# A change to a kernel

A Trainium2 kernel in raw Bass. Each change is traced through the code before it is run; then its result is given, and at the end why.

## The inputs

From the reference program:

~~~python
D_MODEL = 1024
BATCH = 1
SEQ = 1024
DEPTH = 2
DEC_BATCH = 8
DEC_SEQ = 8
PAST_LEN = 1024
PAGE_SIZE = 128
N_EVEN = (DEPTH + 1) // 2
N_ODD = DEPTH // 2
PLE_DIM = 256
D_FF = 4 * D_MODEL
HG_WIDTH = D_MODEL // 2
HG_HEADS = 4
HG_DK = HG_WIDTH // HG_HEADS
HG_DV = HG_DK
HG_CHUNK = 64
DA_WIDTH = D_MODEL - HG_WIDTH
DA_HEADS = 4
DA_DV = DA_WIDTH // DA_HEADS
DA_DH = DA_DV // 2
DA_QK = DA_HEADS * 2 * DA_DH
Q_BLOCK = 128
IN_SPLITS = [HG_WIDTH, 2 * HG_WIDTH, 3 * HG_WIDTH, 4 * HG_WIDTH,
             4 * HG_WIDTH + DA_QK, 4 * HG_WIDTH + 2 * DA_QK]
IN_COLS = 4 * HG_WIDTH + 2 * DA_QK + DA_WIDTH
RW_HEAD = 64
RW_HEADS = D_MODEL // RW_HEAD
RW_DECAY_LORA = 64
RW_A_LORA = 64
RW_V_LORA = 32
RW_GATE_LORA = 160
ALPHA = (2.0 * DEPTH) ** 0.25
BETA = (8.0 * DEPTH) ** -0.25
LN_EPS = 1e-5
RMS_EPS = 1e-6
GN_EPS = 64e-5
F_MIN = 1e-30
NEG_BIG = -1e30
kernel_name = 'hybrid_hgrn2_diffattn_rwkv7_step'
~~~

The reference program's inputs, by name, type and shape:

~~~text
x_prompt: float32 [1, 1024, 1024]
x_sample: float32 [8, 8, 1024]
cache_k: float32 [1, 80, 128, 4, 2, 64]
cache_v: float32 [1, 80, 128, 4, 128]
state_hgrn: float32 [1, 8, 4, 128, 128]
state_wkv: float32 [1, 8, 16, 64, 64]
state_shift: float32 [1, 8, 1024]
page_table: int32 [8, 8]
p_prompt: float32 [2, 1, 1024, 256]
p_sample: float32 [2, 8, 8, 256]
w_in_even: float32 [1, 1024, 3584]
w_out_even: float32 [1, 1024, 1024]
hg_lb_logits: float32 [1, 512]
hg_norm_g: float32 [1, 128]
da_lam_q1: float32 [1, 64]
da_lam_k1: float32 [1, 64]
da_lam_q2: float32 [1, 64]
da_lam_k2: float32 [1, 64]
da_norm_g: float32 [1, 128]
rw_mix: float32 [1, 6, 1024]
rw_w_r: float32 [1, 1024, 1024]
rw_w_k: float32 [1, 1024, 1024]
rw_w_v: float32 [1, 1024, 1024]
rw_w_o: float32 [1, 1024, 1024]
rw_w0: float32 [1, 1024]
rw_w1: float32 [1, 1024, 64]
rw_w2: float32 [1, 64, 1024]
rw_a0: float32 [1, 1024]
rw_a1: float32 [1, 1024, 64]
rw_a2: float32 [1, 64, 1024]
rw_v0: float32 [0, 1024]
rw_v1: float32 [0, 1024, 32]
rw_v2: float32 [0, 32, 1024]
rw_g1: float32 [1, 1024, 160]
rw_g2: float32 [1, 160, 1024]
rw_k_k: float32 [1, 1024]
rw_k_a: float32 [1, 1024]
rw_r_k: float32 [1, 16, 64]
rw_lnx_g: float32 [1, 1024]
rw_lnx_b: float32 [1, 1024]
ln1_g: float32 [2, 1024]
ln1_b: float32 [2, 1024]
ln2_g: float32 [2, 1024]
ln2_b: float32 [2, 1024]
mlp_up: float32 [2, 1024, 4096]
mlp_down: float32 [2, 4096, 1024]
ple_proj: float32 [2, 256, 1024]
ple_gate: float32 [2, 1024, 1024]
~~~

## The kernel

This version passes the check below. Parts that the changes do not touch are left out, as marked.

~~~python
import math
from contextlib import ExitStack
import concourse.bass as bass
from concourse import mybir
F32 = mybir.dt.float32
F32R = mybir.dt.float32r
BF16 = mybir.dt.bfloat16
I32 = mybir.dt.int32
ALU = mybir.AluOpType
ACT = mybir.ActivationFunctionType
AX = mybir.AxisListType
P = 128
D = 1024
KT = D // P
TP = 1024
NSEQ, LSEQ = 8, 8
TS = NSEQ * LSEQ
T = TP + TS
BLKS = TP // P
HEADS = 4
# ... lines 21 to 26 left out
SPANS = [(0, 512), (512, 512), (1024, TS)]
CUTS = [(0, 364), (364, 364), (728, 360)]
SLOTS = 6
BANK = 512
NEG = -1e30
LEVELS = 7
KV_SLOTS = 5
CH = 64
# ... lines 35 to 41 stand in the diff
    "mlp1": (4, 16, 16), "ple1": (4, 4, 4),
}
def before(stage, count):
    total = 0
    for name, sizes in STAGES.items():
        if name == stage:
            return total
        total += count(name, *sizes)
# ... lines 50 to 52 left out
def unit(stage, i, u):
    _, _, per = STAGES[stage]
    slots = SLOTS if stage == "in" else 2
    slot = u % slots
    base = before(stage, lambda s, t, j, n: t * in_slot(s, slot, n))
    return slot, i * in_slot(stage, slot, per) + (base + u // slots)
def job(stage, i, j):
# ... lines 60 to 66 stand in the diff
    base = before(stage, lambda s, t, n, u: 0 if s in ("in", "lora") else t * n)
    return i * per + (base + j)
# ... lines 69 to 85 left out
def trunk_program(nc, a, o):
    with ExitStack() as ctx:
        def sb(name, cols, dt=F32, rows=P):
# ... lines 89 to 91 left out
        xa = sb("xa", KT * T)
# ... lines 93 to 97 left out
        ring = sb("ring", SLOTS * 1024)
        ident = sb("ident", P)
        ones = sb("ones", P)
# ... lines 101 to 114 left out
        ps = ctx.enter_context(nc.psum_tensor("ps", [P, 8 * BANK], F32))
        EPS_LN, EPS_RMS, EPS_GN, TEN_LN2, NLAM, LAMC = (cst[:, n:n + 1] for n in range(6))
        def xs(t, k, lo=0, n=T):
            return t[:, k * T + lo:k * T + lo + n]
        def blocks(t, width=P):
            return t[:, 0:BLKS * width].rearrange("p (n c) -> p n c", c=width)
        def carve(start, sizes, of=None):
            of = big if of is None else of
            got, at = {}, start
            for name, cols in sizes:
                got[name] = of[:, at:at + cols]
                at += cols
            return got
        e = carve(KT * T, [("QH", T), ("GH", T), ("HG", T), ("T1", T),
                           ("FH", T), ("QB", T), ("EB", T), ("ML", LEVELS * T),
# ... lines 130 to 136 stand in the diff
        xin = big[:, 0:9 * D]
        prow = e["SC"][:, 0:256]
        lamv = e["GM"][:, 0:256]
        pl = carve(8 * T, [("ROWS", 9 * PLE)])
# ... lines 141 to 172 left out
        w_land = [sem(f"w_land{s}") for s in range(SLOTS)]
        w_used = [sem(f"w_used{s}") for s in range(SLOTS)]
        job_done = sem("job_done")
        job_free = [sem(f"job_free{q}") for q in range(2)]
        (in_rows, in_x, in_misc, consts, par_tr, par_ok, xt_done, xt_copied, lam_ok,
# ... lines 178 to 181 left out
         srinv, attn_done, kv_used) = (sem(n) for n in (
# ... lines 183 to 210 left out
        def pset(q, lo=0, n=T, r0=0, r1=P):
            return ps[r0:r1, q * 3 * BANK + lo:q * 3 * BANK + lo + n]
# ... lines 213 to 217 left out
        def bank(b, n=BANK, lo=0, r0=0, r1=P):
            return ps[r0:r1, b * BANK + lo:b * BANK + lo + n]
        def group_pair(name, pair):
            g0, g1 = pair
# ... lines 222 to 228 stand in the diff
            eng.wait_ge(hg_stored, 32 * i + 32)
            eng.sem_inc(passed, 1)
# ... lines 231 to 243 left out
        def _(sp):
# ... lines 245 to 248 left out
            for half, rows in ((0, rows0), (1, rows1)):
                at = 0
                for src, n in rows:
                    flat = src.flatten().rearrange("(r c) -> r c", c=P)
                    sp.dma_start(prow[at:at + n, half * P:(half + 1) * P], flat).then_inc(in_rows, 16)
# ... lines 254 to 259 left out
            sp.dma_start(xin[0:TS, BLKS * D:9 * D], a["x_sample"].rearrange("b t c -> (b t) c")).then_inc(in_x, 16)
            def load_unit(stage, i, u, src, kt=KT, width=P):
                slot, used = unit(stage, i, u)
                sp.wait_ge(w_used[slot], used + 1)
                dst = ring[:, slot * 1024:slot * 1024 + kt * width].rearrange("p (k c) -> p k c", c=width)
# ... lines 265 to 274 stand in the diff
                             ).then_inc(s0_land, 16)
            def load_kv(i):
                load_pages(sp, i, 0, kv_land)
# ... lines 278 to 284 stand in the diff
                load_in(i + 1, range(SLOTS, 7))
            load_kv(HEADS - 1)
            def load_square(stage, src):
                with sp.Fori(0, STAGES[stage][0]) as i:
                    for j in range(4):
                        load_unit(stage, i, j, src[:, bass.ds(i * 512 + j * P, P)])
            def load_mlp(layer):
# ... lines 292 to 302 left out
                with sp.Fori(0, 4) as i:
                    for j in range(2):
                        cols = bass.ds(i * 256 + j * P, P)
# ... lines 306 to 350 left out
            for b in range(9):
                n = P if b < BLKS else TS
                dst = o["y_prompt"][0][b * P:(b + 1) * P, :] if b < BLKS else \
                    o["y_sample"].rearrange("b t c -> (b t) c")
                sp.wait_ge(y_rows, b + 1)
                sp.dma_start(dst, yout[0:n, b * D:(b + 1) * D]).then_inc(y_stored, 16)
            sp.wait_ge(y_stored, 9 * 16)
            sp.wait_ge(shift_stored, 2 * 16)
            sp.wait_ge(kv_stored, HEADS * 4 * 16)
            sp.wait_ge(hg_stored, HEADS * 2 * 16)
            sp.wait_ge(wkv_stored, KT * 2 * 16)
        @block.gpsimd
        def _(pool):
# ... lines 364 to 415 left out
            with pool.Fori(0, HEADS) as i:
# ... lines 417 to 423 left out
                for name, t in (("k", e["KO"]), ("v", e["DV"])):
# ... lines 425 to 427 left out
                    pool.dma_start(ds_[:, bass.ds(i * P, P)], t[0:TS, 1024:1152]).then_inc(kv_stored, 16)
# ... lines 429 to 511 left out
        def _(act):
            def f(out, in_, func, **kw):
                return act.activation(out, in_, func, **kw)
            for q in range(2):
                act.drain().then_inc(job_free[q], 1)
# ... lines 517 to 522 left out
            for k in range(KT):
                act.wait_ge(xt_done, k + 1)
                f(xs(xa, k), pset(k % 2), ACT.Copy).then_inc(xt_copied, 1)
            def rsqrt_mean(dst, src, n, eps):
# ... lines 527 to 532 stand in the diff
            act.wait_ge(lam_ok, 1)
# ... lines 534 to 559 stand in the diff
                f(e["T1"], e["T1"], ACT.Exp).then_inc(hg_exp, 1)
                for lv in range(LEVELS):
                    act.wait_ge(hg_pre, i * 10 + 4 + lv)
# ... lines 563 to 587 stand in the diff
                    n = (qb + 1) * P
                    act.wait_ge(nmax_ok, i * 8 + qb + 1)
                    if qb:
                        act.wait_ge(wtr_done, i * 12 + (qb if qb < 5 else 2 * qb - 4))
                    f(e["P0"][:, 0:n], bank(3, n), ACT.Exp, scale=0.125, bias=small[:, 26:27],
                      accum_out=small[:, 28:29])
# ... lines 594 to 599 stand in the diff
                        if g == 0 and qb:
# ... lines 601 to 606 stand in the diff
                        act.wait_ge(sqk_done, i * 16 + 2 * b - 1)
                    f(e["KTS"][:, 0:512], bank(6), ACT.Copy).then_inc(kta_ok, 1)
# ... lines 609 to 614 stand in the diff
                act.drain().then_inc(swt_ok, 1)
# ... lines 616 to 623 stand in the diff
                    f(ln[f"SQ{k}"], xs(src, k), ACT.Square).then_inc(ln_sq, 1)
                split_w(stage, 0, 0)
                if n % 2:
                    split_w(stage, 0, 1, 256)
                    act.wait_ge(pt_tr, n)
                    f(xs(pt_hi, 0), pset(0), ACT.Copy).then_inc(xhi_ok, 1)
                act.wait_ge(ln_var, n + 1)
                rsqrt_mean(ln["RSTD"], pset(1), D, EPS_LN).then_inc(ln_rstd, 1)
                for k in range(KT):
                    act.wait_ge(ln_y, 8 * n + k + 1)
                    f(xs(x_hi if n % 2 == 0 else h_hi, k), xs(xa, k), ACT.Identity,
                      bias=par[:, b + k:b + k + 1]).then_inc(xhi_ok, 1)
                for k in range(KT):
                    act.wait_ge(xlo_ok, split_base(f"norm{n}") + k + 1)
                    f(xs(xa, k), xs(xa, k), ACT.Identity, bias=par[:, b + k:b + k + 1]).then_inc(ln_done, 1)
            def split_w(stage, i, j, cols=1024):
                slot, used = unit(stage, i, j)
                act.wait_ge(w_land[slot], used * 16 + 16)
                act.wait_ge(job_done, job(stage, i, j)[2] - 1)
                f(w_hi[j % 2][:, 0:cols], ring[:, slot * 1024:slot * 1024 + cols], ACT.Copy).then_inc(whi_ok, 1)
            def square(stage, hi, src):
                split_w(stage, 0, 0)
                for k in range(KT):
                    f(xs(hi, k), xs(src, k), ACT.Copy).then_inc(xhi_ok, 1)
                for t in range(1, KT):
                    split_w(stage, t // 4, t % 4)
            def mlp(layer):
                stage = f"mlp{layer}"
                def trip(i, final):
                    for j in range(1, 2 * KT + 1):
# ... lines 654 to 657 left out
                        if j <= KT:
                            t = j - 1
                            q, used, n = job(stage, i, t)
                            act.wait_ge(job_done, n + 1)
# ... lines 662 to 664 left out
                            last.then_inc(job_free[q], 1)
                            act.drain().then_inc(relu_ok, 1)
                            act.wait_ge(hid_ok, i * 8 + (32 * layer + t + 1))
                            f(xs(h_hi, t), hidden, ACT.Copy).then_inc(hhi_ok, 1)
# ... lines 669 to 673 left out
                for t in range(KT):
                    if t + 1 < KT:
                        split_w(stage, (t + 1) // 2, (t + 1) % 2 * 2)
                    q, used, n = job(stage, t // 2, t % 2 * 2)
                    act.wait_ge(job_done, n + 1)
# ... lines 679 to 681 left out
                    last.then_inc(job_free[q], 1)
# ... lines 683 to 685 left out
            act.wait_ge(attn_done, HEADS)
# ... lines 687 to 696 left out
            for j, (dst, src, func) in enumerate((
                    (hid_wa[0:64, :], (0, 64), ACT.Tanh), (hid_wa[64:P, :], (64, P), ACT.Copy),
                    (hid_g1, (0, P), ACT.Sigmoid), (hid_g2[0:32, :], (0, 32), ACT.Sigmoid))):
                q, used, n = job("lora", 0, j)
                act.wait_ge(job_done, n + 1)
                for from_, lo, n in pieces(q, *src):
                    last = f(like(dst[:, lo:lo + n], lo), from_, func)
                last.then_inc(job_free[q], 1)
            act.drain().then_inc(lora_ok, 1)
            act.wait_ge(shift_stored, 32)
            def evacuate(m, name, i, j):
                q, used, n = job(name, i, j)
                act.wait_ge(job_done, n + 1)
# ... lines 710 to 712 left out
                last.then_inc(job_free[q], 1)
# ... lines 714 to 716 left out
            for m, name in enumerate("rkv"):
                split_w(name, 0, 0)
                for k in range(KT):
                    act.wait_ge(xm_ok, 3 + m * KT + k + 1)
                    f(xs(r_hi, k), xs(mixed[1], k), ACT.Copy).then_inc(xhi_ok, 1)
# ... lines 722 to 791 left out
            def inverse(i, n=None):
                act.wait_ge(ws_tr, i + 1)
                f(w["ST0"], bank(5), ACT.Copy).then_inc(ws_ok, 1)
                for lv in range(1, RWL):
                    if lv < 3:
                        act.wait_ge(x_done, i * 10 + x_at(lv, -1))
                        f(w["X"][:, 1024:1088], bank(4, CH, CH), ACT.Copy)
                        f(w["XT"][:, 1024:1088], bank(4, CH, 2 * CH), ACT.Copy).then_inc(x_ok, 1)
# ... lines 800 to 808 left out
            def states(i, n=None):
                act.wait_ge(tu_done, i * 3 + 1)
                f(gs_tu, bank(4, P).rearrange("p (m c) -> p m c", m=2), ACT.Copy).then_inc(tu_ok, 1)
                act.wait_ge(tu_done, i * 3 + 2)
                f(g_tu[0], bank(2, 1024).rearrange("p (n m c) -> p n m c", m=2, c=CH), ACT.Copy).then_inc(tu_ok, 1)
                if n is not None:
                    exponents(n)
                for c in range(NCH):
# ... lines 817 to 820 left out
                    f(w["S"][:, (c + 1) * CH:(c + 2) * CH], bank(c % 2, CH, c // 2 * CH), ACT.Identity,
                      scale=small[:, 40 + c:41 + c]).then_inc(st_ok, 1)
# ... lines 823 to 826 left out
                f(w["YS"][:, TP:T], bank(7, TS), ACT.Copy).then_inc(ev_ok, 1)
# ... lines 828 to 830 left out
                f(w["SO"][:, 512:576], bank(6, CH), ACT.Copy).then_inc(ev_ok, 1)
                f(w["SO"][:, 0:512], bank(4), ACT.Copy).then_inc(ev_ok, 1)
# ... lines 833 to 862 left out
        def _(v):
            def tt(out, x, y, op):
                return v.tensor_tensor(out, x, y, op)
# ... lines 866 to 892 left out
            v.drain()
            seqs = lambda t: t[:, TP:T].rearrange("p (b s) -> p b s", s=LSEQ)
# ... lines 895 to 905 stand in the diff
                v.tensor_scalar(e["EB"], e["FH"], 1e-30, 2.0 ** 50, ALU.max, ALU.mult)
                v.drain()
# ... lines 908 to 914 stand in the diff
                v.drain().then_inc(hg_pre, 1)
                b8 = blocks(e["GH"])
                tt(blocks(e["T1"]), b8[:, :, P - 1:P].broadcast_to([P, BLKS, P]), b8, ALU.subtract)
                tt(seqs(e["T1"]), seqs(e["GH"])[:, :, 7:8].broadcast_to([P, NSEQ, LSEQ]), seqs(e["GH"]), ALU.subtract)
# ... lines 919 to 923 left out
                for lv in range(LEVELS):
                    lo, up, m, n = halves(e["GH"], lv)
                    mlo, mup, _, _ = halves(e["ML"][:, lv * T:(lv + 1) * T], lv)
                    mid = lo[:, :, m - 1:m].broadcast_to([P, n, m])
# ... lines 928 to 939 stand in the diff
                v.drain().then_inc(hg_ready, 1)
                for blk in range(9):
                    r, nl, t = (P, 8, P) if blk < BLKS else (TS, 4, TS)
                    v.wait_ge(gram_done, i * 9 + blk + 1)
# ... lines 944 to 964 left out
                for b in range(NSEQ):
                    at = TP + b * LSEQ + LSEQ - 1
# ... lines 967 to 970 left out
                v.wait_ge(rinv_ok, i + 1)
                tt(e["QH"], pset(0), e["T1"], ALU.mult)
                v.drain()
                v.scalar_tensor_tensor(out=lo8[:, bass.ds(i * T, T)], in0=e["QH"], scalar=par[:, 248:249],
                                       in1=e["HG"], op0=ALU.mult, op1=ALU.mult)
                v.drain().then_inc(hg_done, 1)
# ... lines 977 to 982 left out
                    v.tensor_copy(qp[rows, :, 64 * c:64 * c + 8], seqs(e["DQ"])[rows])
                    v.tensor_copy(qa[rows, 64 * c:64 * c + 64], e["DQ"][rows, TP:T])
                v.drain().then_inc(qp_ok, 1)
                for qb in range(BLKS):
                    n = (qb + 1) * P
                    v.wait_ge(qk_done, i * 8 + qb + 1)
# ... lines 989 to 997 left out
                    v.wait_ge(probs_ok, i * 8 + qb + 1)
# ... lines 999 to 1002 left out
                    v.tensor_scalar(e["P1"][:, 0:n], e["P1"][:, 0:n], small[:, 35:36], None, ALU.mult)
                    v.drain()
                    v.scalar_tensor_tensor(out=e["P1"][:, 0:n], in0=e["P0"][:, 0:n], scalar=small[:, 34:35],
                                           in1=e["P1"][:, 0:n], op0=ALU.mult, op1=ALU.add)
# ... lines 1007 to 1026 left out
                v.wait_ge(srinv, i + 1)
                tt(e["P1"], pset(0), e["P0"], ALU.mult)
                v.drain()
                v.tensor_scalar(lo8[:, bass.ds(i * T + 4 * T, T)], e["P1"], par[:, 249:250], 1.0 - LAM_INIT,
                                ALU.mult, ALU.mult)
                v.memset(qa[:, 0:64], 0.0)
                v.drain().then_inc(attn_done, 1)
            def split_w(stage, i, j, cols=1024):
                slot, used = unit(stage, i, j)
                v.wait_ge(whi_ok, halved(stage, i, j) + 1)
                tt(w_lo[j % 2][:, 0:cols], ring[:, slot * 1024:slot * 1024 + cols], w_hi[j % 2][:, 0:cols].bitcast(F32),
                   ALU.subtract).then_inc(w_used[slot], 1)
                v.drain().then_inc(wlo_ok, 1)
            def residual(stage, res, src, hi, lo):
# ... lines 1041 to 1045 left out
                for t in range(KT):
                    if t + 1 < KT:
                        split_w(stage, (t + 1) // 4, (t + 1) % 4)
                    q, used, n = job(stage, t // 4, t % 4)
# ... lines 1050 to 1059 left out
            def norm(n, src, g, b, stage):
# ... lines 1061 to 1068 left out
                if n % 2:
                    split_w(stage, 0, 1, 256)
                    base = split_base(f"pt{n // 2}")
# ... lines 1072 to 1091 left out
            def mlp(layer):
                stage = f"mlp{layer}"
                v.memset(z_scale, ALPHA)
                def trip(i, final):
                    v.drain().then_inc(hlo_ok, 1)
                    for j in range(1, 2 * KT + 1):
# ... lines 1098 to 1113 left out
                        if t >= KT:
                            q, used, n = job(stage, i, t)
# ... lines 1116 to 1133 left out
                for t in range(KT):
                    if t + 1 < KT:
                        split_w(stage, (t + 1) // 2, (t + 1) % 2 * 2)
                    q, used, n = job(stage, t // 2, t % 2 * 2 + 1)
# ... lines 1138 to 1165 left out
            for n, m in enumerate((1, 4, 5)):
                if n >= 2:
                    v.wait_ge(xm_used, n - 1)
                for k in range(KT):
                    at = 64 + m * 8 + k
# ... lines 1171 to 1173 left out
            for n, m in enumerate((0, 2, 3)):
# ... lines 1175 to 1177 left out
                for k in range(KT):
                    at = 64 + m * 8 + k
# ... lines 1180 to 1250 left out
            def level_mask(i, lv, h):
                v.wait_ge(p1_done, i * 9 + (2 * lv + 1 + (h >= 0) if lv < 3 else lv + 4))
                lm = lmask[:, lv * CH:(lv + 1) * CH]
                dst = "P1" if lv else "X"
# ... lines 1255 to 1260 left out
            def chunks(n, p=None):
# ... lines 1262 to 1274 left out
                if p is not None:
# ... lines 1276 to 1282 left out
                    tt(xa[:, bass.ds(p * T, T)], w["YS"], w["GT"], ALU.mult).then_inc(rw_out, 1)
# ... lines 1284 to 1300 left out
            def states(i, n=None):
# ... lines 1302 to 1312 left out
                tt(w["QT"][:, 0:TP], bank(2, 1024), w["QT"][:, 0:TP], ALU.add).then_inc(mhq_ok, 1)
# ... lines 1314 to 1358 left out
        def _(pe):
            def mm(out, lhsT, rhs, start=True, stop=True):
                return pe.matmul(out, lhsT, rhs, start=start, stop=stop, skip_group_check=True)
            def warm(b, n):
                for _ in range(n):
                    mm(bank(b, P), ones[:, :], ident[:, :])
            for s in range(SLOTS):
                pe.drain().then_inc(w_used[s], 1)
# ... lines 1367 to 1369 left out
            pe.transpose(bank(6, 126, P), prow[0:126, P:2 * P], ident[0:126, 0:126]).then_inc(par_tr, 1)
            pe.wait_ge(in_x, 32)
            for k in range(KT):
                if k >= 2:
                    pe.wait_ge(xt_copied, k - 1)
                for b in range(9):
                    n = P if b < BLKS else TS
                    last = pe.transpose(pset(k % 2, b * P, n), xin[0:n, b * D + k * P:b * D + (k + 1) * P],
                                        ident[0:n, 0:n])
                last.then_inc(xt_done, 1)
            pe.wait_ge(xt_copied, KT)
# ... lines 1381 to 1388 stand in the diff
                    pe.wait_ge(w_land[slot], before_ * 16 + 16)
                    for k in range(kts):
                        for out, lo, n in spans:
                            last = mm(out, ring[:, slot * 1024 + k * width:slot * 1024 + k * width + m],
                                      xs(rhs, g * KT + k, lo, n), g == 0 and k == 0,
                                      g == n_units - 1 and k == kts - 1)
# ... lines 1395 to 1433 stand in the diff
                        at = (lv - 1) * T + blk * P
                        lhsT = e["FH"][:, blk * P:blk * P + n] if lv == 0 else ml[:, at:at + n]
# ... lines 1436 to 1446 stand in the diff
                last.then_inc(u_done, 1)
                pe.wait_ge(vm_ok, i + 1)
# ... lines 1449 to 1457 stand in the diff
                    if c:
                        last = mm(o_, e["SS"][:, c * P:(c + 1) * P], e["QB"][:, c * P:(c + 1) * P], False, True)
                mm(pset(0, TP, TS), e["VH"][0:TS, 1024:1152], e["SC"][0:TS, TP:T], True, False)
                for b in range(NSEQ):
                    at = TP + b * LSEQ
# ... lines 1463 to 1478 stand in the diff
                    n = (qb + 1) * P
                    for c, bk in ((0, 3), (1, 6)):
                        rows = slice(64 * c, 64 * c + 64)
                        for lo in range(0, n, BANK):
                            m = min(BANK, n - lo)
                            last = mm(bank(bk, m, lo), e["DQ"][rows, qb * P:(qb + 1) * P], e["DK"][rows, lo:lo + m])
                    last.then_inc(qk_done, 1)
                scores(0)
# ... lines 1487 to 1493 stand in the diff
                        if qb or g:
                            pe.wait_ge(wt_ok, i * 12 + done + g)
# ... lines 1496 to 1507 stand in the diff
                    per = len(range(s, 16, KV_SLOTS))
                    for land in (kv_land[s], kv_odd_land[s]):
                        pe.wait_ge(land, i * (64 * per) + 64 * (n // KV_SLOTS + 1))
                    return kv_slot(n)
                for b in range(NSEQ):
# ... lines 1513 to 1521 left out
                    for g in range(2):
                        pe.wait_ge(kta_ok if g == 0 else ktd_ok, i * 8 + b + 1)
                        last = mm(bank(3 + g), e["QP"][:, b * P:(b + 1) * P], e["KTS"][:, g * 512:(g + 1) * 512],
                                  b == 0, b == NSEQ - 1)
# ... lines 1526 to 1537 stand in the diff
                    for g in range(PAGES):
                        at = TP + b * LSEQ
                        last = mm(pset(0, at, LSEQ), kv[:, g * P:(g + 1) * P],
                                  e["WTS"][:, g * 64 + b * 8:g * 64 + b * 8 + 8], False, b == 7 and g == 7)
# ... lines 1542 to 1549 stand in the diff
                pe.wait_ge(wlo_ok, halved(stage, i, j) + 1)
                for k in range(kts):
# ... lines 1552 to 1559 left out
                last.then_inc(job_done, 1)
# ... lines 1561 to 1565 left out
            def norm(n):
                pe.wait_ge(ln_acc, n + 1)
                wide(0, ones[:, :], accum).then_inc(ln_mean, 1)
# ... lines 1569 to 1611 left out
            pe.transpose(bank(7, P, 0, 0, 72), rows4[3][:, 0:72], ident[:, :]).then_inc(sg_tr, 1)
# ... lines 1613 to 1627 left out
            for q, s in ((0, "v"), (1, "v")):
                used = job("rout", 0, q)[1]
                pe.wait_ge(job_free[q], used + 1)
# ... lines 1631 to 1675 left out
            def gram(blk):
                for m in range(2):
                    for h, q in tiles:
                        c, at = blk * P + q * CH, blk % 2 * 256 + m * P
# ... lines 1680 to 1999 left out
~~~

## The check

Each version is built for the chip and then run in the instruction-level simulator with its race detector on. The run must end, and the outputs must be finite and agree with the reference within bounds. A version can fail by a data race, a semaphore race, a deadlock, NaN or inf, wrong values, a read of memory that it has not written, or a refusal by the build. The simulator fills memory that was never written with NaN and refuses most reads of bytes that still belong to an earlier tile. The race detector takes semaphore waits and drains, with what follows from them, as order. Queue order serves between TensorE's matmuls and transposes, except in the row-tile case below; on another engine it does not order a compute instruction's write after an earlier compute instruction's read, whatever the distance. It also counts as data races, when nothing orders them, two engines on one PSUM bank and 32-partition quadrant, reads included; two matmuls from different row tiles of one tiling mode into one bank and quadrant; and two Pool instructions in which different Q7 cores both read or both write the same 16 partitions, the cores being counted from each operand's start partition. A wait on an engine's compute instruction covers its earlier compute instructions. Most reads of SBUF or PSUM bytes last written under another tensor's name are refused, padding included.

## Change 1, to the kernel above

~~~diff
--- before.py
+++ after.py
@@ -35,7 +35,7 @@
 NCH = TP // CH
 RWL = 6
 STAGES = {
-    "in": (4, 7, 7), "out": (2, 4, 4),
+    "in": (4, 13, 7), "out": (2, 4, 4),
     "mlp0": (4, 16, 16), "ple0": (4, 4, 4),
     "lora": (1, 4, 4), "r": (2, 4, 4), "k": (2, 4, 4), "v": (2, 4, 4),
     "rout": (2, 4, 4),
@@ -60,7 +60,7 @@
     _, per, _ = STAGES[stage]
     q = j % 2
     in_trip = len(range(q, per, 2))
-    base = before(stage, lambda s, t, n, u: t * len(range(q, n, 2)))
+    base = before(stage, lambda s, t, n, u: 0 if s == "in" else t * len(range(q, n, 2)))
     return q, i * in_trip + (base + j // 2), i * per + (before(stage, lambda s, t, n, u: t * n) + j)
 def halved(stage, i, j):
     _, per, _ = STAGES[stage]
@@ -130,7 +130,7 @@
                            ("VH", 1152), ("SC", T), ("GM", 1024), ("S0", 1024),
                            ("DQ", T), ("DK", T), ("DV", 1152), ("RM", T), ("MK", 1024), ("KO", 1152)])
         e.update(carve((KT + 7) * T, [("SS", 1152), ("KDT", 1152), ("VM", 1024), ("SN", 1024)]))
-        e.update(carve((KT + 4) * T, [("P0", T), ("P1", T), ("WT", 1024), ("QP", T), ("KV", 3 * 1024),
+        e.update(carve((KT + 5) * T, [("P0", T), ("P1", T), ("WT", 1024), ("QP", T), ("KV", 3 * 1024),
                                       ("KTS", 1024), ("WTS", 576)]))
         lo8 = big[:, 0:KT * T]
         mixed = [big[:, KT * T:2 * KT * T], big[:, 2 * KT * T:3 * KT * T]]
@@ -222,7 +222,7 @@
             return w[name][:, 0:1024].rearrange("p (g c) -> p g c", c=256)[:, g0:g1 + 1:g1 - g0]
         def kv_slot(n):
             s = n % KV_SLOTS
-            at = s * 1024 if s < 3 else KT * T + (s - 3) * 1024
+            at = s * 1024 if s < 3 else (KT + 1) * T + (s - 3) * 1024
             return (e["KV"] if s < 3 else big)[:, at:at + 1024]
         def load_pages(eng, i, odd, land):
             eng.wait_ge(hg_done, i + 1)
@@ -265,10 +265,10 @@
                 sp.dma_start(dst, src.rearrange("(k p) c -> p k c", p=P)).then_inc(w_land[slot], 16)
             def load_in(i, jobs):
                 for j in jobs:
-                    part = (0, 1, 3, 2, 4, 5, 6)[j]
+                    part = (1, 0, 3, 2, 4, 5, 6)[j]
                     load_unit("in", i, j, a["w_in_even"][0][:, bass.ds(i * P + part * 512, P)])
             def load_s0(i):
-                if not isinstance(i, int) or i:
+                if i:
                     sp.wait_ge(attn_done, i)
                 sp.dma_start(e["S0"].rearrange("p (b v) -> p b v", v=P),
                              a["state_hgrn"][0][:, bass.ds(i, 1)].rearrange("b a k v -> k (a b) v")
@@ -278,7 +278,7 @@
             sp.wait_ge(in_misc, 5 * 16)
             load_in(0, range(7))
             load_s0(0)
-            with sp.Fori(0, HEADS - 1) as i:
+            for i in range(HEADS - 1):
                 load_in(i + 1, range(SLOTS))
                 load_kv(i)
                 load_s0(i + 1)
@@ -527,6 +527,11 @@
                 f(dst, src, ACT.Ln, scale=1.0 / n, bias=eps)
                 act.drain()
                 return f(dst, dst, ACT.Exp, scale=-0.5)
+            def rsqrt_sums(dst):
+                f(dst[:, 0:1024], bank(3, 1024), ACT.Ln, scale=1.0 / P, bias=EPS_RMS)
+                f(dst[:, 1024:T], bank(2, TS, 64), ACT.Ln, scale=1.0 / P, bias=EPS_RMS)
+                act.drain()
+                return f(dst, dst, ACT.Exp, scale=-0.5)
             def by_block(dst, q):
                 f(dst[:, 0:1024], pset(q, 0, 1024), ACT.Copy)
                 return f(dst[0:TS, 1024:1152], pset(q, 1024, P, 0, TS), ACT.Copy)
@@ -534,26 +539,20 @@
             f(small[:, 20:22], small[:, 18:20], ACT.Exp)
             f(small[:, 12:16], small[:, 8:12], ACT.Exp)
             act.drain().then_inc(lam_ok, 1)
-            with act.Fori(0, HEADS) as i:
-                def job_is_done(j):
-                    q, used, n = job("in", i, j)
-                    act.wait_ge(job_done, n + 1)
-                    return q
-                q = job_is_done(0)
-                f(e["T1"], pset(q), ACT.Sigmoid).then_inc(in_evac, 1)
-                q = job_is_done(1)
-                f(e["FH"], pset(q), ACT.Sigmoid).then_inc(job_free[q], 1)
-                act.drain().then_inc(in_evac, 1)
-                q = job_is_done(2)
-                f(e["HG"], pset(q), ACT.Sigmoid).then_inc(job_free[q], 1)
-                act.drain().then_inc(in_evac, 1)
+            def in_done(i, p):
+                act.wait_ge(job_done, i * 13 + (p + 1))
+            def first(i, p, b):
+                lo, n = CUTS[p % 3]
+                in_done(i, p)
+                f(e["QH" if p // 3 else "FH"][:, lo:lo + n], bank(b, n, 64), ACT.Copy).then_inc(in_evac, 1)
+            def head(i, more):
+                act.drain()
+                f(e["FH"], e["FH"], ACT.Sigmoid).then_inc(hg_exp, 1)
+                f(e["ML"][:, 6 * T:7 * T], e["QH"], ACT.Sigmoid).then_inc(hg_exp, 1)
                 act.wait_ge(hg_pre, i * 10 + 1)
                 f(e["T1"], e["T1"], ACT.Ln)
                 f(e["EB"], e["EB"], ACT.Ln)
                 act.drain().then_inc(hg_exp, 1)
-                q = job_is_done(3)
-                by_block(e["VH"], q).then_inc(job_free[q], 1)
-                act.drain().then_inc(in_evac, 1)
                 act.wait_ge(hg_pre, i * 10 + 2)
                 f(e["EB"], e["GH"], ACT.Exp).then_inc(hg_exp, 1)
                 act.wait_ge(hg_pre, i * 10 + 3)
@@ -563,25 +562,34 @@
                     n = T if lv < 3 else TP
                     t = e["ML"][:, lv * T:lv * T + n]
                     f(t, t, ACT.Exp).then_inc(hg_exp, 1)
-                q = job_is_done(4)
-                f(e["DQ"], pset(q), ACT.Copy).then_inc(job_free[q], 1)
-                act.drain().then_inc(in_evac, 1)
-                q = job_is_done(5)
-                f(e["DK"], pset(q), ACT.Copy).then_inc(job_free[q], 1)
-                act.drain().then_inc(in_evac, 1)
-                q = job_is_done(6)
-                by_block(e["DV"], q).then_inc(job_free[q], 1)
-                act.drain().then_inc(in_evac, 1)
+                in_done(i, 6)
+                f(e["HG"][:, 0:1024], bank(6, 1024), ACT.Sigmoid)
+                f(e["HG"][:, 1024:T], bank(5, TS, 64), ACT.Sigmoid).then_inc(in_evac, 1)
+                in_done(i, 7)
+                by_block(e["VH"], 0).then_inc(in_evac, 1)
+                in_done(i, 8)
+                f(e["DQ"], pset(1), ACT.Copy).then_inc(in_evac, 1)
+                in_done(i, 9)
+                f(e["DK"], pset(0), ACT.Copy).then_inc(in_evac, 1)
                 act.wait_ge(kdt_done, i + 1)
                 by_block(e["KDT"], 1)
                 act.drain().then_inc(kdt_ok, 1)
+                in_done(i, 10)
+                f(e["DV"][:, 0:512], bank(0), ACT.Copy).then_inc(in_evac, 1)
+                in_done(i, 11)
+                f(e["DV"][0:TS, 1024:1152], bank(1, P, 0, 0, TS), ACT.Copy).then_inc(in_evac, 1)
+                in_done(i, 12)
+                f(e["DV"][:, 512:1024], bank(5), ACT.Copy).then_inc(in_evac, 1)
                 act.wait_ge(o_done, i + 1)
                 f(e["QH"], pset(0), ACT.Square).then_inc(o_sq, 1)
+                act.wait_ge(ko_done, i + 1)
+                f(e["KO"][:, 0:1024], bank(6, 1024), ACT.Copy)
+                f(e["KO"][0:TS, 1024:1152], bank(5, P, 64, 0, TS), ACT.Copy)
+                act.drain().then_inc(ko_ok, 1)
                 act.wait_ge(ss_done, i + 1)
-                rsqrt_mean(e["T1"], pset(1), P, EPS_RMS).then_inc(rinv_ok, 1)
-                act.wait_ge(ko_done, i + 1)
-                by_block(e["KO"], 1)
-                act.drain().then_inc(ko_ok, 1)
+                rsqrt_sums(e["T1"]).then_inc(rinv_ok, 1)
+                if more:
+                    first(i + 1, 0, 5)
                 act.wait_ge(hg_done, i + 1)
                 act.wait_ge(hg_stored, 32 * i + 32)
                 for qb in range(BLKS):
@@ -594,6 +602,8 @@
                     f(e["P1"][:, 0:n], bank(6, n), ACT.Exp, scale=0.125, bias=small[:, 27:28],
                       accum_out=small[:, 29:30])
                     act.drain().then_inc(probs_ok, 1)
+                    if more and qb in (2, 4, 6):
+                        first(i + 1, qb // 2, 2)
                     for g in range(1 if qb < 4 else 2):
                         m = min(4, qb + 1 - 4 * g) * P
                         act.wait_ge(wtr_done, i * 12 + (qb if qb < 5 else 2 * qb - 4) + g + 1)
@@ -601,6 +611,8 @@
                             act.wait_ge(pv_done, i * 8 + qb)
                         f(e["WT"][:, g * 512:g * 512 + m], bank(5, m), ACT.Copy)
                         act.drain().then_inc(wt_ok, 1)
+                if more:
+                    first(i + 1, 4, 2)
                 for b in range(NSEQ):
                     act.wait_ge(ktr_done, i * 16 + 2 * b + 1)
                     if b:
@@ -609,6 +621,8 @@
                 act.wait_ge(s_nmax, i + 1)
                 f(e["P0"], pset(1), ACT.Exp, scale=0.125, bias=small[:, 31:32], accum_out=small[:, 32:33])
                 act.drain().then_inc(s_probs, 1)
+                if more:
+                    first(i + 1, 5, 2)
                 act.wait_ge(swt_done, i + 1)
                 f(e["WTS"][:, 0:512], bank(6), ACT.Copy)
                 f(e["WTS"][0:TS, 512:576], bank(7, 64, 0, 0, TS), ACT.Copy)
@@ -616,8 +630,13 @@
                 act.wait_ge(so_done, i + 1)
                 f(e["P1"], pset(0), ACT.Square).then_inc(so_sq, 1)
                 act.wait_ge(sss_done, i + 1)
-                rsqrt_mean(e["P0"], pset(1), P, EPS_RMS).then_inc(srinv, 1)
+                rsqrt_sums(e["P0"]).then_inc(srinv, 1)
                 act.wait_ge(kv_stored, 64 * i + 64)
+            for p in range(6):
+                first(0, p, p)
+            with act.Fori(0, HEADS - 1) as i:
+                head(i, True)
+            head(HEADS - 1, False)
             def norm(n, src, b, stage):
                 for k in range(KT):
                     act.wait_ge(ln_xc, 8 * n + k + 1)
@@ -895,11 +914,8 @@
             with v.Fori(0, HEADS) as i:
                 v.tensor_copy(cur[:, 0:1], small[:, bass.ds(i, 1)])
                 v.tensor_copy(cur[:, 1:2], small[:, bass.ds(i + 4, 1)])
-                v.wait_ge(in_evac, i * 7 + 1)
-                q, _, _ = job("in", 0, 0)
-                tt(e["QH"], e["T1"], pset(q), ALU.mult).then_inc(job_free[q], 1)
-                v.drain()
-                v.wait_ge(in_evac, i * 7 + 2)
+                v.drain()
+                v.wait_ge(hg_exp, i * 12 + 1)
                 v.tensor_scalar(e["FH"], e["FH"], cur[:, 1:2], cur[:, 0:1], ALU.mult, ALU.add)
                 v.drain()
                 v.tensor_scalar(e["T1"], e["FH"], 2.0 ** -50, None, ALU.max)
@@ -908,7 +924,9 @@
                 v.tensor_scalar(e["EB"], e["EB"], 1.0, None, ALU.min)
                 v.tensor_scalar(e["FH"], e["FH"], -1.0, 1.0, ALU.mult, ALU.add)
                 v.drain().then_inc(hg_pre, 1)
-                v.wait_ge(hg_exp, i * 10 + 1)
+                v.wait_ge(hg_exp, i * 12 + 2)
+                tt(e["QH"], e["QH"], e["ML"][:, 6 * T:7 * T], ALU.mult)
+                v.wait_ge(hg_exp, i * 12 + 3)
                 tt(e["QB"], e["T1"], e["EB"], ALU.add)
                 v.drain()
                 v.tensor_tensor_scan(e["GH"], e["RM"], e["QB"], 0.0, ALU.mult, ALU.add)
@@ -928,12 +946,12 @@
                     tt(mup, up, mid, ALU.subtract)
                     tt(mlo, mid, lo, ALU.subtract)
                     v.drain().then_inc(hg_pre, 1)
-                v.wait_ge(hg_exp, i * 10 + 2)
+                v.wait_ge(hg_exp, i * 12 + 4)
                 tt(e["QB"], e["QH"], e["EB"], ALU.mult)
-                v.wait_ge(hg_exp, i * 10 + 3)
+                v.wait_ge(hg_exp, i * 12 + 5)
                 tt(e["T1"], e["T1"], e["FH"], ALU.mult)
                 for lv in range(LEVELS):
-                    v.wait_ge(hg_exp, i * 10 + 4 + lv)
+                    v.wait_ge(hg_exp, i * 12 + 6 + lv)
                     mlo, mup, _, _ = halves(e["ML"][:, lv * T:(lv + 1) * T], lv)
                     tt(mup, mup, halves(e["QH"], lv)[1], ALU.mult)
                     tt(mlo, mlo, halves(e["FH"], lv)[0], ALU.mult)
@@ -1381,8 +1399,7 @@
             def project(stage, i, j, units, rhs, kts=KT, m=P, row=0, width=P, release=True):
                 q, used, _ = job(stage, i, j)
                 pe.wait_ge(job_free[q], used + 1)
-                spans = [(pset(q, lo, n), lo, n) for lo, n in SPANS] if stage == "in" else [
-                    (bank(3 * q + b, n, 0, row, row + m), lo, n) for b, (lo, n) in enumerate(CUTS)]
+                spans = [(bank(3 * q + b, n, 0, row, row + m), lo, n) for b, (lo, n) in enumerate(CUTS)]
                 n_units = len(units)
                 for g, u in enumerate(units):
                     slot, before_ = unit(stage, i, u)
@@ -1395,39 +1412,78 @@
                     if release:
                         last.then_inc(w_used[slot], 1)
                 (pe.drain() if release else last).then_inc(job_done, 1)
-            def project_rows(stage, i, j, u, lhs):
-                q, used, _ = job(stage, i, j)
-                pe.wait_ge(job_free[q], used + 1)
-                slot, before_ = unit(stage, i, u)
-                pe.wait_ge(w_land[slot], before_ * 16 + 16)
-                for b in range(9):
-                    n = P if b < BLKS else TS
-                    for k in range(KT):
-                        last = mm(pset(q, b * P, P, 0, n), xs(lhs, k, b * P, n),
-                                  ring[:, slot * 1024 + k * P:slot * 1024 + (k + 1) * P], k == 0, k == KT - 1)
-                last.then_inc(w_used[slot], 1)
+            def landed_in(i, pos):
+                slot, used = unit("in", i, pos)
+                pe.wait_ge(w_land[slot], used * 16 + 16)
+            def in_part(i, pos, k):
+                slot = unit("in", i, pos)[0]
+                return ring[:, slot * 1024 + k * P:slot * 1024 + (k + 1) * P]
+            def used_in(i, pos, last):
+                last.then_inc(w_used[unit("in", i, pos)[0]], 1)
                 pe.drain().then_inc(job_done, 1)
+            def first(i, p, b, k0=0, k1=KT):
+                pos, c = divmod(p, 3)
+                lo, n = CUTS[c]
+                if k0 == 0:
+                    if i:
+                        pe.wait_ge(in_evac, 13 * i + p)
+                    if c == 0:
+                        landed_in(i, pos)
+                for k in range(k0, k1):
+                    last = mm(bank(b, n, 64), in_part(i, pos, k), xs(xa, k, lo, n), k == 0, k == KT - 1)
+                if k1 == KT:
+                    if c == 2:
+                        used_in(i, pos, last)
+                    else:
+                        last.then_inc(job_done, 1)
+            def wide_in(i, pos, spans, at=0, to=3 * KT):
+                if at == 0:
+                    landed_in(i, pos)
+                for n in range(at, to):
+                    out, (lo, cols) = spans[n % 3], SPANS[n % 3]
+                    last = mm(out, in_part(i, pos, n // 3), xs(xa, n // 3, lo, cols), n < 3, n >= 3 * KT - 3)
+                if to == 3 * KT:
+                    used_in(i, pos, last)
+            def rows_part(i, pos, b, out):
+                n = P if b < BLKS else TS
+                for k in range(KT):
+                    last = mm(out, xs(xa, k, b * P, n), in_part(i, pos, k), k == 0, k == KT - 1)
+                return last
             def wide(q, lhsT, rhs, start=True, stop=True):
                 for lo, n in SPANS:
                     last = mm(pset(q, lo, n), lhsT, rhs[:, lo:lo + n], start, stop)
                 return last
+            def sums(src):
+                for b in range(2):
+                    mm(bank(3 + b), ones[:, :], src[:, b * BANK:(b + 1) * BANK])
+                return mm(bank(2, TS, 64), ones[:, :], src[:, TP:T])
             def rows_of(q, src):
                 for b in range(9):
                     n = P if b < BLKS else TS
                     last = pe.transpose(pset(q, b * P, P, 0, n), src[:, b * P:b * P + n], ident[:, :])
                 return last
-            with pe.Fori(0, HEADS) as i:
-                for j in range(7):
-                    if j in (3, 6):
-                        project_rows("in", i, j, j, xa)
-                    else:
-                        project("in", i, j, [j], xa)
-                pe.wait_ge(in_evac, i * 7 + 7)
+            for p in range(6):
+                first(0, p, p)
+            for i in range(HEADS):
+                more = i + 1 < HEADS
+                pe.wait_ge(in_evac, 13 * i + 6)
+                wide_in(i, 2, (bank(6), bank(7), bank(5, TS, 64)))
+                if i:
+                    pe.wait_ge(attn_done, i)
+                landed_in(i, 3)
+                for b in range(9):
+                    last = rows_part(i, 3, b, pset(0, b * P, P, 0, P if b < BLKS else TS))
+                used_in(i, 3, last)
+                pe.wait_ge(in_evac, 13 * i + 7)
+                wide_in(i, 4, (bank(3), bank(4), bank(5, TS)))
                 pe.wait_ge(hg_ready, i + 1)
+                pe.wait_ge(in_evac, 13 * i + 8)
                 ml = e["ML"]
                 for blk in range(9):
                     n, nl = (P, 8) if blk < BLKS else (TS, 4)
                     bk = 3 if blk % 2 else 6
+                    if blk == 1:
+                        pe.wait_ge(in_evac, 13 * i + 9)
                     if blk >= 2:
                         pe.wait_ge(gram_used, i * 9 + blk - 1)
                     for lv in range(nl):
@@ -1436,11 +1492,15 @@
                         rhs = e["QH"][:, blk * P:blk * P + n] if lv == 0 else ml[:, at:at + n]
                         last = mm(bank(bk, n, lv * P, 0, n), lhsT, rhs)
                     last.then_inc(gram_done, 1)
-                warm(0, 3)
+                    wide_in(i, 5, (bank(0), bank(1), bank(2, TS)), blk * 8 // 3, (blk + 1) * 8 // 3)
                 pe.wait_ge(gram_used, i * 9 + 8)
                 rows_of(1, e["T1"]).then_inc(kdt_done, 1)
+                pe.wait_ge(in_evac, 13 * i + 10)
+                landed_in(i, 6)
+                for b in range(4):
+                    last = rows_part(i, 6, b, bank(0, P, b * P))
+                last.then_inc(job_done, 1)
                 pe.wait_ge(gram_used, i * 9 + 9)
-                warm(0, 7)
                 pe.wait_ge(kdt_ok, i + 1)
                 for c in range(BLKS):
                     last = mm(bank(6, P, c * P), e["KDT"][:, c * P:(c + 1) * P], e["VH"][:, c * P:(c + 1) * P])
@@ -1449,9 +1509,13 @@
                 for g in range(2):
                     last = mm(bank(3 + g), e["KDT"][0:TS, 1024:1152], e["VM"][0:TS, g * 512:(g + 1) * 512])
                 last.then_inc(us_done, 1)
-                warm(0, 10)
+                rows_part(i, 6, 8, bank(1, P, 0, 0, TS)).then_inc(job_done, 1)
+                for b in range(4, BLKS):
+                    last = rows_part(i, 6, b, bank(5, P, (b - 4) * P))
+                used_in(i, 6, last)
                 pe.wait_ge(states_ok, i + 1)
                 pe.wait_ge(s0_land, 16 * i + 16)
+                pe.wait_ge(in_evac, 13 * i + 12)
                 for c in range(BLKS):
                     o_ = pset(0, c * P, P)
                     last = mm(o_, e["VH"][:, c * P:(c + 1) * P], e["SC"][:, c * P:(c + 1) * P], True, c == 0)
@@ -1463,16 +1527,19 @@
                     last = mm(pset(0, at, LSEQ), e["S0"][:, b * P:(b + 1) * P], e["QB"][:, at:at + LSEQ],
                               False, b == NSEQ - 1)
                 last.then_inc(o_done, 1)
-                warm(5, 6)
+                pe.wait_ge(in_evac, 13 * i + 13)
+                for b in range(BLKS):
+                    pe.transpose(bank(6, P, b * P), e["DK"][:, b * P:(b + 1) * P], ident[:, :])
+                pe.transpose(bank(5, P, 64, 0, TS), e["DK"][:, TP:T], ident[:, :]).then_inc(ko_done, 1)
                 pe.wait_ge(o_sq, i + 1)
                 pe.wait_ge(sn_ok, i + 1)
-                wide(1, ones[:, :], e["QH"]).then_inc(ss_done, 1)
-                warm(6, 16)
+                sums(e["QH"]).then_inc(ss_done, 1)
+                pe.wait_ge(ko_ok, i + 1)
+                if more:
+                    first(i + 1, 0, 5)
+                else:
+                    warm(5, 16)
                 pe.wait_ge(rinv_ok, i + 1)
-                rows_of(1, e["DK"]).then_inc(ko_done, 1)
-                warm(6, 7)
-                pe.wait_ge(ko_ok, i + 1)
-                pe.wait_ge(hg_done, i + 1)
                 def scores(qb):
                     if qb:
                         pe.wait_ge(probs_ok, i * 8 + qb)
@@ -1487,7 +1554,12 @@
                 for qb in range(BLKS):
                     if qb + 1 < BLKS:
                         scores(qb + 1)
-                    warm(2, 8 if qb == 0 else 3)
+                    if qb == 0:
+                        pe.wait_ge(hg_done, i + 1)
+                    if more:
+                        first(i + 1, 1 + qb // 2, 2, qb % 2 * 4, qb % 2 * 4 + 1)
+                    else:
+                        warm(2, 3)
                     pe.wait_ge(w_ok, i * 8 + qb + 1)
                     done = qb if qb < 5 else 2 * qb - 4
                     for g in range(1 if qb < 4 else 2):
@@ -1496,12 +1568,17 @@
                         for n in range(4 * g, min(4 * g + 4, qb + 1)):
                             last = pe.transpose(bank(5, P, (n - 4 * g) * P), e["P1"][:, n * P:(n + 1) * P], ident[:, :])
                         last.then_inc(wtr_done, 1)
-                    warm(2, 2)
+                    if more:
+                        first(i + 1, 1 + qb // 2, 2, qb % 2 * 4 + 1, qb % 2 * 4 + 2)
+                    else:
+                        warm(2, 2)
                     pe.wait_ge(wt_ok, i * 12 + done + (1 if qb < 4 else 2))
                     for n in range(qb + 1):
                         last = mm(pset(0, qb * P, P), e["DV"][:, n * P:(n + 1) * P], e["WT"][:, n * P:(n + 1) * P],
                                   n == 0, n == qb)
                     last.then_inc(pv_done, 1)
+                    if more:
+                        first(i + 1, 1 + qb // 2, 2, qb % 2 * 4 + 2, qb % 2 * 4 + 4)
                 pe.wait_ge(qp_ok, i + 1)
                 def landed(n):
                     s = n % KV_SLOTS
@@ -1526,12 +1603,16 @@
                         if b == NSEQ - 1 and g == 1:
                             last = mm(bank(5, 64), qa[:, :], e["DK"][:, TP:T])
                         last.then_inc(sqk_done, 1)
+                if more:
+                    first(i + 1, 5, 2)
                 pe.wait_ge(s_comb, i + 1)
                 for n in range(9):
                     m = P if n < BLKS else TS
                     last = mm(bank(6, 64, n * 64, 0, m), e["P0"][:, n * P:n * P + m], qa[:, 0:64])
                 last.then_inc(swt_done, 1)
                 pe.wait_ge(swt_ok, i + 1)
+                if more:
+                    pe.wait_ge(in_evac, 13 * i + 19)
                 mm(pset(0, TP, TS), e["DV"][0:TS, 1024:1152], e["WTS"][0:TS, 512:576], True, False)
                 for b in range(NSEQ):
                     kv = landed(NSEQ + b)
@@ -1542,8 +1623,8 @@
                     last.then_inc(kv_used, 1)
                 pe.drain().then_inc(so_done, 1)
                 pe.wait_ge(so_sq, i + 1)
-                wide(1, ones[:, :], e["P1"]).then_inc(sss_done, 1)
-                pe.wait_ge(attn_done, i + 1)
+                sums(e["P1"]).then_inc(sss_done, 1)
+            pe.wait_ge(attn_done, HEADS)
             def dense(stage, i, j, hi, lo, kts=KT, ready=None, read=None):
                 q, used, _ = job(stage, i, j)
                 pe.wait_ge(job_free[q], used + 1)
~~~

### Trace

1. The hunks in order.
 - `STAGES["in"]` becomes (4, 13, 7), and `job` drops "in" from its `job_free` base.
 - The P0/P1/WT/QP/KV/KTS/WTS carve moves up by T. `kv_slot` 3 and 4 move from `KT * T` to `(KT + 1) * T`.
 - SP swaps the first two weight parts and unrolls its loop.
 - ACT gains `rsqrt_sums`, `first` and `head`. It evacuates head i+1 during head i's attention, with new `in_evac`, `job_done` and `hg_exp` counts.
 - V takes QH from `QH * ML[6]` and uses 12 `hg_exp` counts a trip.
 - PE gains `first`, `wide_in`, `rows_part` and `sums`, with new banks and interleaving. KO transposes move earlier, and the `hg_done` wait moves behind `scores(0)` and `scores(1)`.

2. `job_done`. Per head PE posts six from `first`, then wide 2, rows 3, wide 4, wide 5, and three DV pieces, which makes 13. ACT waits `i * 13 + (p + 1)` in the same order. The later base is 4*13 = 52 through `t * n`. "in" no longer touches `job_free`, whose only early increment is ACT's drain, so the base of 0 agrees. Closed.

3. `in_evac`. ACT posts six firsts, HG 7, VH 8, DQ 9, DK 10, DV 11, 12 and 13. PE's wait `13 * i + 19` is the sixth first of head i+1. Closed.

4. `hg_exp`. Two sigmoids, the Ln drain (3), EB (4), T1 (5) and seven levels (6 to 12) give 12. V waits for 1, 2, 3, 4, 5 and 6+lv. V reads ML[6] as the sigmoid, then drains before it rewrites ML[6]. ACT's sigmoid reads its own copies after `act.drain()`. Closed.

5. Weight slots. Position 0 is part 1 and goes to FH; position 1 is part 0 and goes to QH. Slot 0 carries positions 0 and 6. SP loads head i+1's position 0 after `w_used[0]` from head i's position 6, which PE posts before `first(i + 1, 0, 5)`. `load_s0(i + 1)` waits for `attn_done`, and position 6 follows it. PE needs that position only in the next trip. No cycle.

6. Does the split projection lose accumulation? At qb=0 it runs k=0, 1, then 2 and 3; at qb=1 it runs 4, 5, then 6 and 7. Part p = 1 ends at qb=1, and p = 4 at qb=7. The only other bank 2 work there is `warm(2, ...)`, in the `else` arm. In the gram loop blk 0 gives 0..2, blk 4 gives 10..13 and blk 8 gives 21..24, so all 24 matmuls run once, starting at n<3 and stopping at n>=21. Closed.

7. Bank handoffs in one head.
 - Wide 2 uses banks 6, 7 and 5, and wide 4 waits for evacuation 7.
 - Grams wait for 8 before interleaving banks 0 to 2, and for 9 before blk 1 uses banks 3 and 4.
 - DV's first half waits for 10. `kdt_ok` precedes the banks 3, 4 and 5 work.
 - The output waits for 12, and KO's bank 5 waits for 13.
 - KO also overwrites banks 6 and 7, where V reads U. `states_ok` stands before it; whether V's last U read precedes that increment is left out.

8. Bank handoffs in attention. `sums` writes bank 2 columns 64..127 after `o_sq`. Its start clears bits, not data, so pset(0) keeps its sums, as the Trainium skill's PSUM page says of `first_mm`. V reads bank 2 until `hg_done`, and PE waits for `hg_done` at qb=0 before `first(..., 2, ...)`. `scores(0)` touches banks 3 and 6, after `rinv_ok` and `ko_ok`. At qb=2, PE starts p=2 after evacuation of p=1, which ACT does once it has made qb=2's probabilities; the scores for those were already issued. No deadlock. In the sample part `13 * i + 19` guards bank 2.

9. Start of head i+1. PE writes banks 6, 7 and 5 before `attn_done`, while ACT reads 3, 4 and 2 and V reads 0 to 2. Banks 6 and 7 were released by `swt_ok`. Banks 0 to 2 wait for `attn_done`. Closed.

10. The new addresses, with T=1088. QH starts at 8T, GH 9T, HG 10T, FH 12T, QB 13T, EB 14T and ML 15T. P0 is now QB and P1 is EB. WT is 15T..15T+1024. QP is 15T+1024..15T+2112. KV is 15T+2112..15T+5184, KTS ends at 15T+6208 and WTS at 15T+6784. ML ends at 15T+7616, so everything fits. WTS overlaps ML[6] from 15T+6528; ACT overwrites it only after `sss_done`, which covers PE's reads. FH and QH are free for the early copies: slots 3 and 4 now cover GH and most of HG, and page loads wait for `hg_done`.

11. What does QP newly cover? SS is 15T..15T+1152 and KDT 15T+1152..15T+2304. The old QP was 14T+1024..15T+1024. It covered SS columns 0..1023 and ended exactly where column 1024 begins. The new QP starts exactly there and covers SS[:, 1024:1152] whole. PE reads `e["SS"][:, c * P:(c + 1) * P]` for c up to 7 only, which is columns 128..1023. SS has nine 128-column places, so place 8 fits the state after the last chunk. The head's two `hg_stored` DMAs (`HEADS * 2 * 16`) are a prompt state and the sample states. The store lines themselves are left out.

12. Is that DMA read ordered before QP's write? V runs `v.drain().then_inc(hg_done, 1)` and then `v.tensor_copy(qp[rows, :, 64 * c:64 * c + 8], ...)`. The wait `hg_stored, 32 * i + 32` is printed for ACT and in `load_pages`. ACT takes it after `hg_done`, so nothing V waited for up to `hg_done` carries it. Under the old layout V's attention writes missed the stored bytes: QP stopped at SS column 1024, and V's KTS half started past SN's end at 15T+4352. V therefore needed no such wait, and the diff adds none. The Trainium skill's DMA page says that only the full completion semaphore shows a DMA is finished. V's lines just before the copy are left out, so a wait there cannot be excluded.

13. The other newly covered bytes. KDT under QP was last read by PE before `us_done`, and `rinv_ok` covers it. WT over SS is written by ACT after `hg_stored`. KV over VM and SN is loaded after the `hg_stored` wait. Only QP is written by an engine with no printed wait on the stores.

14. Counts, banks and slots close. The likeliest first failure is a data race in head 0: V writing QP over SS columns 1024..1151 while the prompt-state store may still read them. It rests on the store's source, inferred from SS's size, and on no unseen V wait. If that is wrong, the forecast is a pass, with bank 2's reuse under attention as the riskiest access, closed by the `hg_done` wait at qb == 0.

Verdict before the run: it fails with a data race (chance of passing: 42 in 100).

### Result

The version passed the check. It also gave the right result on a Trainium2 chip.

## Why change 1 passed

A near version failed with a data race:

~~~text
PsumBankConflict: PSUM bank conflict (core 0): PE WRITE(ps) and the earlier Activation READ(ps) both use PSUM bank 5, partitions 0-31, and nothing orders them: the earlier instruction is Activation instruction #33 and engine PE is only synchronized with Activation instructions through #18.
Prior Instruction I-4509 : ACT Activation out=[dt.float32@big_set+11904:[[34816, 128], [1, 64]]] in=[dt.float32@ps_set+2624:[[4096, 128], [1, 64]], 0, 1, 0] func=ActivationFunctionType.Sigmoid  update:S[in_evac]++1
[cut]
~~~

From that version to this one (the hunks that bear on the fault; 11 others are left out):

~~~diff
--- before.py
+++ after.py
@@ -1466,4 +1475,5 @@
                     last = rows_part(i, 3, b, pset(0, b * P, P, 0, P if b < BLKS else TS))
                 used_in(i, 3, last)
+                pe.wait_ge(in_evac, 13 * i + 7)
                 wide_in(i, 4, (bank(3), bank(4), bank(5, TS)))
                 pe.wait_ge(hg_ready, i + 1)
~~~

The place most easily broken is PSUM bank 5 between two wide projections. `wide_in(i, 2, (bank(6), bank(7), bank(5, TS, 64)))` leaves 64 columns there. ACT reads them with `f(e["HG"][:, 1024:T], bank(5, TS, 64), ACT.Sigmoid).then_inc(in_evac, 1)`. PE then computes the rows of position 3 in banks 0 to 2; its next write to bank 5 is `wide_in(i, 4, (bank(3), bank(4), bank(5, TS)))`, which writes columns 0 to 63 of the same bank. Disjoint columns do not help: the Trainium skill's PSUM page says two engines on one bank and 32-partition quadrant collide, and the message applies the same rule.

The near version lacked `pe.wait_ge(in_evac, 13 * i + 7)` before that second projection. Its message fits exactly. The ACT read is at PSUM offset 2624 = 5*512 + 64. Its output is at 11904 = 10*1088 + 1024, the sample part of HG. Its update is `in_evac`. PE was synchronized with ACT only through #18, short of #33. The cut message does not print the PE instruction, so `wide_in(i, 4, ...)` is the likely writer, being the next PE write to bank 5. HG's sigmoid carries the seventh `in_evac` increment of the trip, so the added wait covers this read. The passing run and the chip run both agree with that.

The trace in hindsight. The forecast was wrong at step 14, which built a race on steps 11 to 13. Step 11 inferred the source of a state store from the size of SS, and step 12 found no printed order between it and `v.tensor_copy(qp[rows, :, 64 * c:64 * c + 8], ...)`, which step 14 turned into a forecast of a race. The address arithmetic holds: QP now covers `SS[:, 1024:1152]`. But neither the store's source nor the waits just before the copy are printed, as the trace said. The printed `eng.sem_inc(passed, 1)` stands straight after the wait on `hg_stored`; no step followed it. Nothing waits on `passed`, and V's lines just before the copy are left out, so what actually orders the copy stays open. The passing version shows no race there.

Step 7 reached the near version's place with "wide 4 waits for evacuation 7", and was right, but quoted no line and did not say that columns 64 to 127 and 0 to 63 share one bank. Step 9 named no release for bank 5 at the start of the next head, though its conclusion holds: ACT's last printed read of bank 5, the `Exp` of `pset(1)` into P0, comes before the drain that posts `swt_ok`, so that wait covers it too.

To carry over. When a change packs results of successive matmul groups into different columns of one PSUM bank, check that PE waits for the other engine's read of the earlier columns before it writes the later ones, or that this read itself waits for the later writes. A race claimed against a store needs the store's source and the writer's waits.
